# A change to a kernel

A Trainium2 kernel in Tile for eight cores. Each change is traced through the code before it is run; then its result is given, and at the end why.

## The reference

~~~python
import jax, jax.numpy as jnp
from jax import lax
import numpy as np
D_MODEL = 1024
BATCH = 1
SEQ = 1024
DEPTH = 1
CHUNK = 64
Q_BLOCK = 128
POOL_WIDTH = D_MODEL // 2
POOL_WINDOWS = (2, 4, 8, 16)
N_POOL_GROUPS = len(POOL_WINDOWS)
POOL_GROUP = POOL_WIDTH // N_POOL_GROUPS
SB_HEAD_DIM = 64
SB_HEADS = (D_MODEL // 2) // SB_HEAD_DIM
SB_WIDTH = SB_HEADS * SB_HEAD_DIM
IN_WIDTH = POOL_WIDTH + 3 * SB_WIDTH
N_BRANCHES = 2
D_FF = 4 * D_MODEL
RMS_EPS = 1e-6
kernel_name = "hybrid_pool_stickbreak_block"
def rmsnorm(x, gain):
    xf = x.astype(jnp.float32)
    y = xf * lax.rsqrt(jnp.mean(xf * xf, axis=-1, keepdims=True) + RMS_EPS)
    return (y * gain.astype(jnp.float32)).astype(x.dtype)
def multiscale_pool(u, w_pool_mix, pool_scale):
    S = u.shape[1]
    uf = u.astype(jnp.float32)
    cs = jnp.concatenate([jnp.zeros_like(uf[:, :1]), jnp.cumsum(uf, axis=1)], axis=1)
    hi = jnp.arange(S) + 1
    outs = []
    for g, w in enumerate(POOL_WINDOWS):
        c0, c1 = g * POOL_GROUP, (g + 1) * POOL_GROUP
        lo = jnp.maximum(hi - w, 0)
        csg = cs[:, :, c0:c1]
        win_sum = csg[:, hi] - csg[:, lo]
        count = (hi - lo).astype(jnp.float32)[None, :, None]
        pooled = win_sum / count - uf[:, :, c0:c1]
        outs.append(jnp.einsum('bsc,cd->bsd', pooled.astype(u.dtype), w_pool_mix[g]))
    y = jnp.concatenate(outs, axis=-1)
    return y * pool_scale
def stick_breaking_attention(q, k, v):
    S = q.shape[2]
    scale = SB_HEAD_DIM ** -0.5
    outs = []
    for blk in range(S // Q_BLOCK):
        t0, t1 = blk * Q_BLOCK, (blk + 1) * Q_BLOCK
        qb, kb, vb = q[:, :, t0:t1], k[:, :, :t1], v[:, :, :t1]
        z = jnp.einsum('bhqd,bhkd->bhqk', qb, kb).astype(jnp.float32) * scale
        mask = jnp.arange(t1)[None, :] < jnp.arange(t0, t1)[:, None]
        log_1mb = jnp.where(mask, jax.nn.log_sigmoid(-z), 0.0)
        tail = lax.cumsum(log_1mb, axis=3, reverse=True) - log_1mb
        attn = jnp.where(mask, jnp.exp(jax.nn.log_sigmoid(z) + tail), 0.0)
        outs.append(jnp.einsum('bhqk,bhkd->bhqd', attn.astype(vb.dtype), vb))
    return jnp.concatenate(outs, axis=2)
def setup_float32(seed: int = 0) -> dict:
    key = jax.random.key(0)
    ks = jax.random.split(key, 20)
    f32 = jnp.float32
    nrm = lambda k, shape, fan_in: jax.random.normal(k, shape, f32) * (fan_in ** -0.5)
    gain = lambda k, n: 1.0 + 0.02 * jax.random.normal(k, (n,), f32)
    return {
        "x": jax.random.normal(ks[0], (BATCH, SEQ, D_MODEL), f32),
        "g_pre_mix": gain(ks[1], D_MODEL),
        "w_in": nrm(ks[2], (D_MODEL, IN_WIDTH), D_MODEL),
        "w_pool_mix": nrm(ks[3], (N_POOL_GROUPS, POOL_GROUP, POOL_GROUP), POOL_GROUP),
        "pool_scale": gain(ks[4], POOL_WIDTH),
        "w_br_pool": nrm(ks[5], (POOL_WIDTH, D_MODEL), POOL_WIDTH),
        "w_br_sb": nrm(ks[6], (SB_WIDTH, D_MODEL), SB_WIDTH),
        "w_gate": nrm(ks[7], (D_MODEL, N_BRANCHES * D_MODEL), D_MODEL),
        "b_gate": 0.01 * jax.random.normal(ks[8], (N_BRANCHES * D_MODEL,), f32),
        "w_out": nrm(ks[9], (D_MODEL, D_MODEL), D_MODEL),
        "g_post_mix": gain(ks[10], D_MODEL),
        "g_pre_mlp": gain(ks[11], D_MODEL),
        "w_up": nrm(ks[12], (D_MODEL, D_FF), D_MODEL),
        "w_down": nrm(ks[13], (D_FF, D_MODEL), D_FF),
        "g_post_mlp": gain(ks[14], D_MODEL),
    }
def reference_float32(x, g_pre_mix, w_in, w_pool_mix, pool_scale, w_br_pool, w_br_sb,
              w_gate, b_gate, w_out, g_post_mix, g_pre_mlp, w_up, w_down, g_post_mlp):
    B, S, _ = x.shape
    for _layer in range(DEPTH):
        h = rmsnorm(x, g_pre_mix)
        proj = jnp.einsum('bsd,de->bse', h, w_in)
        u_pool = proj[..., :POOL_WIDTH]
        qkv = proj[..., POOL_WIDTH:].reshape(B, S, 3, SB_HEADS, SB_HEAD_DIM)
        q, k, v = (jnp.transpose(qkv[:, :, i], (0, 2, 1, 3)) for i in range(3))
        y_pool = jnp.einsum('bsc,cd->bsd', multiscale_pool(u_pool, w_pool_mix, pool_scale), w_br_pool)
        o_sb = stick_breaking_attention(q, k, v)
        o_sb = jnp.transpose(o_sb, (0, 2, 1, 3)).reshape(B, S, SB_WIDTH)
        y_sb = jnp.einsum('bsc,cd->bsd', o_sb, w_br_sb)
        gates = jax.nn.sigmoid(jnp.einsum('bsd,de->bse', h, w_gate) + b_gate)
        merged = gates[..., :D_MODEL] * y_pool + gates[..., D_MODEL:] * y_sb
        mix = jnp.einsum('bsd,de->bse', merged, w_out)
        x = x + rmsnorm(mix, g_post_mix)
        h2 = rmsnorm(x, g_pre_mlp)
        a = jnp.square(jax.nn.relu(jnp.einsum('bsd,df->bsf', h2, w_up)))
        ff = jnp.einsum('bsf,fd->bsd', a, w_down)
        x = x + rmsnorm(ff, g_post_mlp)
    return x
_drawn_inputs = setup_float32
def setup_float32(seed=0):
    import zlib
    import numpy as np
    out = dict(_drawn_inputs(seed))
    spreads = {}
    factors = {'g_pre_mix': 3.071,
     'pool_scale': 13.29,
     'b_gate': 23.428,
     'g_post_mix': 10.557,
     'g_pre_mlp': 37.414,
     'g_post_mlp': 60.537}
    for name, (base, spread) in spreads.items():
        noise = np.random.default_rng([zlib.crc32(name.encode()), seed]).standard_normal(out[name].shape)
        drawn = base * np.exp(spread * noise) if base else spread * noise
        out[name] = __import__('jax').numpy.asarray(drawn.astype(out[name].dtype))
    for name, factor in factors.items():
        out[name] = (out[name] * factor).astype(out[name].dtype)
    return out
def setup_inputs():
    return {k: jnp.asarray(v).astype(jnp.bfloat16) for k, v in setup_float32(0).items()}
def reference(**inputs):
    out = reference_float32(**{k: v.astype(jnp.float32) for k, v in inputs.items()})
    return jax.tree.map(lambda v: v.astype(jnp.bfloat16), out)
~~~

## The kernel

This version passes the check below.

~~~python
import functools
import ml_dtypes
import numpy as np
from concourse import bass, mybir
from concourse.libnrt import (
    TRN2_NUM_CORES_PER_NODE,
    PhysicalAddress,
    get_dma_mask_from_physical,
    logical_to_physical_core_id,
)
from concourse.kernels.custom_comms.operand import DstId, remote_transfer
BF = mybir.dt.bfloat16
FH = mybir.dt.float16
F32 = mybir.dt.float32
FR = mybir.dt.float32r
ACT = mybir.ActivationFunctionType
ALU = mybir.AluOpType
GROUPS = [list(range(8))]
NODE = TRN2_NUM_CORES_PER_NODE
EPS = 1e-6
WINDOWS = (2, 4, 8, 16)
def input_shard_spec():
    return {
        "w_up": (None, "hbm"),
        "w_down": ("hbm", None),
    }
@functools.cache
def _phys(node_id_4):
    return [logical_to_physical_core_id(lg, node_id_4, trn_type="TRN2") for lg in range(NODE)]
def _peers(arm):
    lg = arm.logical
    base = lg - lg % 8
    return _phys(arm.node_id_4)[base:base + 8], lg % 8
def _pick(mask, n, taken):
    es = [e for e in range(16) if (mask & ~taken) >> e & 1][:n]
    assert len(es) == n
    return sum(1 << e for e in es)
@functools.cache
def _spread(me, peers):
    masks = {p: get_dma_mask_from_physical(me, p) for p in peers}
    cross = 0xFFFF
    for m in masks.values():
        cross &= m
    out, taken = {}, 0
    for p in sorted(peers, key=lambda p: bin(masks[p]).count("1")):
        m = masks[p]
        if bin(m).count("1") == 16:
            m = m & ~cross
        out[p] = _pick(m, 2, taken)
        taken |= out[p]
    return out
@functools.cache
def _pair_plan(node_id_4):
    phys_of = [logical_to_physical_core_id(lg, node_id_4, trn_type="TRN2") for lg in range(NODE)]
    out = {}
    for lg, ps in enumerate(phys_of):
        pd = phys_of[lg ^ 1]
        out[ps] = (pd, get_dma_mask_from_physical(ps, pd))
    return out
def _bands():
    t = np.arange(128)
    d = t[None, :] - t[:, None]
    tab = np.zeros((8, 128, 3, 128), np.float32)
    for c in range(8):
        w = WINDOWS[c // 2]
        eye = (d == 0).astype(np.float32)
        near = ((d >= 0) & (d < w)).astype(np.float32)
        tab[c, :, 0] = near / w - eye
        tab[c, :, 1] = ((d + 128 < w) & (d + 128 >= 0)) / w
        tab[c, :, 2] = near / np.minimum(t + 1, w)[None, :] - eye
    return tab.astype(np.float16)
def kernel(tc, ins, outs):
    nc = tc.nc
    x2 = ins["x"][0]
    out = outs[0][0]
    eye = np.eye(128)
    ki, qi = np.arange(128)[:, None], np.arange(128)[None, :]
    c_id16 = nc.inline_tensor(eye.astype(np.float16), name="c_id16")
    cb = np.stack([eye, np.where(ki < qi, 0.0, -1e30)], 1).astype(ml_dtypes.bfloat16)
    c_b = nc.inline_tensor(np.ascontiguousarray(cb), name="c_b")
    tri = np.stack([-(ki >= qi).astype(np.float32), -np.ones((128, 128), np.float32)], 1)
    c_tri = nc.inline_tensor(np.ascontiguousarray(tri), name="c_tri")
    c_band = nc.inline_tensor(_bands(), name="c_band")
    sp = nc.sync.partition_id()
    POOL = [mybir.EngineType.Pool]
    with (
        tc.sbuf_pool(name="const", bufs=1) as cp,
        tc.sbuf_pool(name="wts", bufs=1) as wp,
        tc.sbuf_pool(name="work", bufs=1) as wk,
        tc.sbuf_pool(name="rg", bufs=1) as rg,
        tc.tile_pool(name="psA", bufs=4, space=bass.MemoryType.PSUM) as psA,
        tc.tile_pool(name="psG", bufs=2, space=bass.MemoryType.PSUM) as psG,
        tc.tile_pool(name="psT", bufs=2, space=bass.MemoryType.PSUM) as psT,
    ):
        class Region:
            def __init__(self, base, size):
                self.base, self.size, self.at, self.tags = base, size, base, {}
            def tile(self, shape, dt, name, tag=None, bufs=1):
                n = int(np.prod(shape[1:])) * (2 if dt in (BF, FH) else 4)
                n = (n + 31) // 32 * 32
                if tag in self.tags:
                    off = self.tags[tag]
                else:
                    off = self.at
                    self.at += n * bufs
                    assert self.at <= self.base + self.size, (name, self.at - self.base, self.size)
                    if tag:
                        self.tags[tag] = off
                kw = dict(tag=tag) if tag else {}
                return rg.tile(list(shape), dt, name=name, offset=off, bufs=bufs, **kw)
            def again(self):
                return Region(self.base, self.size)
        KB = 1024
        early = Region(0, 48 * KB)
        attn = Region(48 * KB, 40 * KB)
        gate = Region(88 * KB, 32 * KB)
        def ps(dt=F32, shape=(128, 512)):
            return psA.tile(list(shape), dt, name="ps", tag="ps")
        def pg_(dt=F32, shape=(128, 512)):
            return psG.tile(list(shape), dt, name="pg", tag="pg")
        def psacc(dt=F32, shape=(128, 512)):
            return psT.tile(list(shape), dt, name="acc", tag="acc")
        cbt = cp.tile([128, 2, 128], BF, name="cbt")
        nc.scalar.dma_start(out=cbt[:], in_=c_b[:, :, :])
        idb, mask = cbt[:, 0, :], cbt[:, 1, :]
        xb = []
        wraw = early.tile([128, 8, 256], BF, name="wraw")
        for r in range(8):
            t = early.tile([128, 1024], BF, name=f"xb{r}")
            nc.sync.dma_start(out=t[:], in_=x2[r * 128:(r + 1) * 128, :])
            xb.append(t)
            if r == 3:
                for i in range(4):
                    off = sp * 64 + (0 if i == 3 else 512 * (i + 1))
                    nc.sync.dma_start(
                        out=wraw[:, :, i * 64:(i + 1) * 64],
                        in_=ins["w_in"][:, bass.ds(off, 64)].rearrange("(k p) c -> p k c", p=128),
                    )
                gpre = cp.tile([128, 8], BF, name="gpre")
                nc.scalar.dma_start(out=gpre[:], in_=ins["g_pre_mix"][:].rearrange("(k p) -> p k", p=128))
        xo = wk.tile([128, 1024], BF, name="xo")
        nc.sync.dma_start(out=xo[:], in_=x2[bass.ds(sp * 128, 128), :])
        id16 = cp.tile([128, 128], FH, name="id16")
        nc.scalar.dma_start(out=id16[:], in_=c_id16[:, :])
        trit = cp.tile([128, 2, 128], FR, name="trit")
        nc.scalar.dma_start(out=trit[:].bitcast(F32), in_=c_tri[:, :, :])
        band = cp.tile([128, 3, 128], FH, name="band")
        nc.sync.dma_start(out=band[:], in_=c_band[bass.ds(sp, 1)].rearrange("o p a b -> p (o a) b"))
        wg = gate.tile([128, 8, 2048], BF, name="wg")
        for i in range(4):
            nc.sync.dma_start(
                out=wg[:, :, i * 512:(i + 1) * 512],
                in_=ins["w_gate"][:, i * 512:(i + 1) * 512].rearrange("(k p) c -> p k c", p=128),
            )
        bg = cp.tile([128, 16], BF, name="bg")
        nc.sync.dma_start(out=bg[:], in_=ins["b_gate"][:].rearrange("(m p) -> p m", p=128))
        wmix = wp.tile([128, 4, 128], BF, name="wmix")
        nc.sync.dma_start(out=wmix[:], in_=ins["w_pool_mix"][:, :, :].rearrange("g p d -> p g d"))
        psc = cp.tile([128, 4], BF, name="psc")
        nc.sync.dma_start(out=psc[:], in_=ins["pool_scale"][:].rearrange("(g p) -> p g", p=128))
        wbp = wp.tile([128, 4, 1024], BF, name="wbp")
        nc.sync.dma_start(out=wbp[:], in_=ins["w_br_pool"][:, :].rearrange("(g p) d -> p g d", p=128))
        wbs = wp.tile([128, 4, 1024], BF, name="wbs")
        nc.sync.dma_start(out=wbs[:], in_=ins["w_br_sb"][:, :].rearrange("(g p) d -> p g d", p=128))
        wo = wp.tile([128, 8, 1024], BF, name="wo")
        nc.sync.dma_start(out=wo[:], in_=ins["w_out"][:, :].rearrange("(k p) d -> p k d", p=128))
        gpm = cp.tile([128, 1024], BF, name="gpm")
        nc.sync.dma_start(out=gpm[:], in_=ins["g_post_mix"][:].partition_broadcast(128))
        gpl = cp.tile([128, 8], BF, name="gpl")
        nc.sync.dma_start(out=gpl[:], in_=ins["g_pre_mlp"][:].rearrange("(k p) -> p k", p=128))
        gpo = cp.tile([128, 1024], BF, name="gpo")
        nc.sync.dma_start(out=gpo[:], in_=ins["g_post_mlp"][:].partition_broadcast(128))
        qT = wk.tile([128, 1024], FH, name="qT")
        kT = wk.tile([128, 1024], FH, name="kT")
        nc.gpsimd.memset(qT[64:128, :], 0.0)
        nc.gpsimd.memset(kT[64:128, :], 0.0)
        nhalf = cp.tile([128, 8], F32, name="nhalf")
        nc.gpsimd.memset(nhalf[:], -0.5)
        ones = cp.tile([128, 128], FH, name="ones")
        nc.gpsimd.memset(ones[:], 1.0)
        epsc = cp.tile([128, 2], F32, name="epsc")
        nc.gpsimd.memset(epsc[:, 0:1], EPS)
        nc.gpsimd.memset(epsc[:, 1:2], float(np.log(0.5)))
        def pool_rsqrt(ss, r, m, scale, w):
            nc.gpsimd.tensor_scalar(out=m, in0=ss, scalar1=scale, scalar2=EPS, op0=ALU.mult, op1=ALU.add)
            nc.gpsimd.tensor_tensor(out=r, in0=m, in1=nhalf[:, 0:w], op=ALU.pow)
        def exchange(dst, body, total, sem=0):
            with tc.collective(replica_groups=GROUPS, shared_outs=[dst], sems=2) as cc:
                passed = cc.remote_sem_update_broadcast(cc.sems[1]).ins
                for arm in tc.SwitchCoreId(POOL, n=2 * NODE):
                    body(cc, arm)
                if total is not None:
                    cc.wait_inc(cc.sems[0], total, acquire=[dst])
                cc.wait_inc(cc.sems[1], passed.remote_sem_inc(), acquire=[dst])
        def all_to_all(dst, src):
            def body(cc, arm):
                peers, me = _peers(arm)
                eng = _spread(int(arm) % NODE, tuple(peers))
                lo = 64 * (me % 2)
                cc.remote_dma_fused([
                    remote_transfer(dst_ids=[DstId(rid=arm.pa.rid, pnc=PhysicalAddress.from_phys(p).pnc)],
                                    dma_engine_mask=eng[p], remote_sem=cc.sems[0].sem,
                                    src=src[:, s, :], dst=dst[lo:lo + 64, me // 2, :])
                    for s, p in enumerate(peers)
                ])
            exchange(dst[:], body, 16)
        def pair_send(dst, src):
            def body(cc, arm):
                pd, msk = _pair_plan(arm.node_id_4)[int(arm) % NODE]
                assert msk == 0xFFFF
                cc.remote_dma_fused([
                    remote_transfer(dst_ids=[DstId(rid=arm.pa.rid, pnc=PhysicalAddress.from_phys(pd).pnc)],
                                    dma_engine_mask=msk, remote_sem=cc.sems[0].sem, src=src, dst=dst)
                ])
            exchange(dst, body, 16)
        gpre32 = cp.tile([128, 8], F32, name="gpre32")
        nc.gpsimd.tensor_copy(out=gpre32[:], in_=gpre[:])
        wi = early.tile([128, 8, 256], FH, name="wi")
        for k in range(8):
            nc.gpsimd.tensor_scalar(out=wi[:, k, :], in0=wraw[:, k, :], scalar1=gpre32[:, k:k + 1], scalar2=None, op0=ALU.mult)
        hT = early.tile([128, 8, 1024], BF, name="hT")
        ssx = cp.tile([128, 8], F32, name="ssx")
        msx = cp.tile([128, 8], F32, name="msx")
        rsx = cp.tile([128, 8], F32, name="rsx")
        rb = attn.tile([128, 1024], F32, name="rb")
        vu = wk.tile([128, 8, 128], FH, name="vu")
        op = wk.tile([128, 8, 128], FH, name="op")
        def squares(r, eng):
            junk = early.tile([128, 1024], BF, name="junk", tag="junk", bufs=2)
            src = xb[r] if r < 8 else xo
            dst = ssx[:, r:r + 1] if r < 8 else sso[:]
            if eng == "a":
                nc.scalar.activation(out=junk[:], in_=src[:], func=ACT.Square, accum_out=dst)
            else:
                nc.vector.scalar_tensor_tensor(out=junk[:], in0=src[:], scalar=1.0, in1=src[:], op0=ALU.mult, op1=ALU.mult, accum_out=dst)
        def flip(r):
            pt = pg_(BF, (128, 8, 128))
            for k in range(8):
                nc.tensor.transpose(pt[:, k, :], xb[r][:, k * 128:(k + 1) * 128], idb)
            nc.vector.tensor_copy(out=hT[:, :, r * 128:(r + 1) * 128], in_=pt[:])
        for h in range(2):
            hs = slice(h * 512, (h + 1) * 512)
            for r in range(4 * h, 4 * h + 4):
                flip(r)
                squares(r, "v" if r in (2, 6) else "a")
            r4 = slice(4 * h, 4 * h + 4)
            pool_rsqrt(ssx[:, r4], rsx[:, r4], msx[:, r4], 1.0 / 1024, 4)
            pq = ps()
            for k in range(8):
                nc.tensor.matmul(pq[:], lhsT=wi[:, k, 0:128], rhs=hT[:, k, hs], start=(k == 0), stop=(k == 7))
            dg = early.tile([128, 4, 128], FH, name="dg", tag="dg", bufs=2)
            for r in range(4):
                nc.vector.tensor_scalar(out=dg[:, r, :], in0=id16[:], scalar1=rsx[:, 4 * h + r:4 * h + r + 1], scalar2=None, op0=ALU.mult)
            prb = ps()
            nc.tensor.matmul(prb[:], lhsT=ones[:], rhs=dg[:].rearrange("p a b -> p (a b)"), start=True, stop=True)
            nc.scalar.copy(out=rb[:, hs], in_=prb[:])
            nc.vector.scalar_tensor_tensor(out=qT[0:64, hs], in0=pq[0:64, :], scalar=0.125, in1=rb[0:64, hs], op0=ALU.mult, op1=ALU.mult)
            nc.vector.tensor_tensor(out=kT[0:64, hs], in0=pq[64:128, :], in1=rb[64:128, hs], op=ALU.mult)
            pv = ps(F32, (128, 4, 128))
            for r in range(4):
                rr = 4 * h + r
                for k in range(8):
                    nc.tensor.matmul(pv[:, r, :], lhsT=hT[:, k, rr * 128:(rr + 1) * 128], rhs=wi[:, k, 128:256], start=(k == 0), stop=(k == 7))
            nc.vector.tensor_tensor(out=vu[:, r4, :], in0=pv[:], in1=rsx[:, r4].unsqueeze(2).to_broadcast([128, 4, 128]), op=ALU.mult)
        for h in range(2):
            pp = ps(F32, (128, 4, 128))
            for r in range(4):
                b = 4 * h + r
                nc.tensor.matmul(pp[:, r, :], lhsT=vu[:, b, :], rhs=band[:, 2 if b == 0 else 0, :], start=True, stop=(b == 0))
                if b:
                    nc.tensor.matmul(pp[:, r, :], lhsT=vu[:, b - 1, :], rhs=band[:, 1, :], start=False, stop=True)
            nc.vector.tensor_copy(out=op[64:128, 4 * h:4 * h + 4, :], in_=pp[64:128])
        poR = wk.tile([128, 4, 128], FH, name="poR")
        all_to_all(poR, op[64:128])
        sso = cp.tile([128, 1], F32, name="sso")
        mso = cp.tile([128, 1], F32, name="mso")
        rso = cp.tile([128, 1], F32, name="rso")
        squares(8, "v")
        pool_rsqrt(sso[:], rso[:], mso[:], 1.0 / 1024, 1)
        hn = early.tile([128, 1024], FH, name="hn")
        nc.gpsimd.tensor_scalar(out=hn[:], in0=xo[:], scalar1=rso[:], scalar2=None, op0=ALU.mult)
        hTo = wk.tile([128, 8, 128], FH, name="hTo")
        pt = pg_(FH, (128, 8, 128))
        for k in range(8):
            nc.tensor.transpose(pt[:, k, :], hn[:, k * 128:(k + 1) * 128], id16[:])
        nc.vector.tensor_tensor(out=hTo[:], in0=pt[:], in1=gpre32[:].unsqueeze(2).to_broadcast([128, 8, 128]), op=ALU.mult)
        def zmat(pz, j, q0, n, diag, last):
            nc.tensor.matmul(pz[:, 0:n], lhsT=kT[:, j * 128:(j + 1) * 128], rhs=qT[:, q0:q0 + n], start=True, stop=False if (diag or not last) else True, skip_group_check=True)
            if diag:
                nc.tensor.matmul(pz[:, 0:128], lhsT=idb, rhs=mask, start=False, stop=last, skip_group_check=True)
        blocks = []
        for h in range(2):
            for j in range(4 * h + 3, -1, -1):
                q0 = max(128 * j, 512 * h)
                blocks.append((h, j, q0, 512 * (h + 1) - q0, j >= 4 * h))
        L, S = {}, {}
        for h, j, q0, n, diag in blocks:
            pz = ps()
            zmat(pz, j, q0, n, diag, True)
            lp = attn.tile([128, n], FR, name=f"L{h}_{j}")
            nc.scalar.activation(out=lp[:], in_=pz[:, 0:n], func=ACT.Softplus)
            L[h, j] = lp
            if j > 0:
                fresh = 128 if diag else 0
                if n == fresh:
                    S[h, j] = lp
                    continue
                s = attn.tile([128, n], FR, name=f"S{h}_{j}")
                if fresh:
                    nc.vector.tensor_copy(out=s[:, 0:128], in_=lp[:, 0:128].bitcast(F32))
                prev = S[h, j + 1]
                nc.vector.tensor_tensor(out=s[:, fresh:n], in0=lp[:, fresh:n].bitcast(F32), in1=prev[:, :].bitcast(F32), op=ALU.add)
                S[h, j] = s
        for h in range(2):
            po = psacc()
            nj = 4 * h + 4
            for j in range(nj):
                q0 = max(128 * j, 512 * h)
                n = 512 * (h + 1) - q0
                diag = j >= 4 * h
                pz = ps()
                zmat(pz, j, q0, n, diag, False)
                lastblk = j == nj - 1
                nc.tensor.matmul(pz[:, 0:n], lhsT=trit[:, 0, :], rhs=L[h, j][:], start=False, stop=lastblk, skip_group_check=True)
                if not lastblk:
                    fresh = 128 if diag else 0
                    nc.tensor.matmul(pz[:, fresh:n], lhsT=trit[:, 1, :], rhs=S[h, j + 1][:], start=False, stop=True, skip_group_check=True)
                at = attn.tile([128, 512], FH, name="at", tag="at", bufs=4)
                nc.scalar.activation(out=at[:, 0:n], in_=pz[:, 0:n], func=ACT.Exp)
                c0 = q0 - 512 * h
                nc.tensor.matmul(po[:, c0:512], lhsT=vu[:, j, :], rhs=at[:, 0:n], start=(j == 0), stop=lastblk, skip_group_check=True)
            nc.vector.tensor_copy(out=op[0:64, 4 * h:4 * h + 4, :], in_=po[0:64, :].rearrange("p (a b) -> p a b", a=4))
        oR = wk.tile([128, 4, 128], FH, name="oR")
        all_to_all(oR, op[0:64])
        bg32 = cp.tile([128, 16], F32, name="bg32")
        nc.gpsimd.tensor_copy(out=bg32[:], in_=bg[:])
        psc32 = cp.tile([128, 4], F32, name="psc32")
        nc.gpsimd.tensor_copy(out=psc32[:], in_=psc[:])
        gpl32 = cp.tile([128, 8], F32, name="gpl32")
        nc.gpsimd.tensor_copy(out=gpl32[:], in_=gpl[:])
        tg = wk.tile([128, 16, 128], F32, name="tg")
        for c in range(4):
            sl = slice(c * 4, (c + 1) * 4)
            pg = pg_(F32, (128, 4, 128))
            for m in range(4):
                mm = c * 4 + m
                for k in range(8):
                    nc.tensor.matmul(pg[:, m, :], lhsT=wg[:, k, mm * 128:(mm + 1) * 128], rhs=hTo[:, k, :], start=(k == 0), stop=(k == 7))
            nc.vector.tensor_tensor(out=tg[:, sl, :], in0=pg[:], in1=bg32[:, sl].unsqueeze(2).to_broadcast([128, 4, 128]), op=ALU.add)
            tanh = nc.scalar.activation(out=tg[:, sl, :], in_=tg[:, sl, :], func=ACT.Tanh, scale=0.5)
        early2 = early.again()
        gate2 = gate.again()
        attn2 = attn.again()
        wu = early2.tile([128, 8, 2048], FH, name="wu")
        for i in range(4):
            nc.sync.dma_start(
                out=wu[:, 2 * i:2 * i + 2, :].bitcast(BF),
                in_=ins["w_up"][i * 256:(i + 1) * 256, :].rearrange("(k p) c -> p k c", p=128),
            )
        wd = attn2.tile([128, 16, 1024], BF, name="wd")
        for i in range(4):
            nc.sync.dma_start(
                out=wd[:, i * 4:(i + 1) * 4, :],
                in_=ins["w_down"][i * 512:(i + 1) * 512, :].rearrange("(k p) c -> p k c", p=128),
            )
        pm = pg_(F32, (128, 4, 128))
        for g in range(4):
            nc.tensor.matmul(pm[:, g, :], lhsT=wmix[:, g, :], rhs=poR[:, g, :], start=True, stop=True)
        ym = wk.tile([128, 4, 128], FH, name="ym")
        nc.vector.tensor_tensor(out=ym[:], in0=pm[:], in1=psc32[:].unsqueeze(2).to_broadcast([128, 4, 128]), op=ALU.mult)
        mp = wk.tile([128, 8, 128], F32, name="mp")
        for c in range(2):
            py = pg_(F32, (128, 4, 128))
            for m in range(4):
                mm = c * 4 + m
                for g in range(4):
                    nc.tensor.matmul(py[:, m, :], lhsT=wbp[:, g, mm * 128:(mm + 1) * 128], rhs=ym[:, g, :], start=(g == 0), stop=(g == 3))
            sl = slice(c * 4, (c + 1) * 4)
            nc.vector.scalar_tensor_tensor(out=mp[:, sl, :], in0=tg[:, sl, :], scalar=1.0, in1=py[:], op0=ALU.add, op1=ALU.mult)
        mT = wk.tile([128, 8, 128], FH, name="mT")
        ms = early2.tile([128, 8, 128], F32, name="ms")
        for c in range(2):
            py = ps(F32, (128, 4, 128))
            for m in range(4):
                mm = c * 4 + m
                for g in range(4):
                    nc.tensor.matmul(py[:, m, :], lhsT=wbs[:, g, mm * 128:(mm + 1) * 128], rhs=oR[:, g, :], start=(g == 0), stop=(g == 3))
            sl = slice(c * 4, (c + 1) * 4)
            nc.vector.scalar_tensor_tensor(out=ms[:, sl, :], in0=tg[:, 8 + c * 4:8 + (c + 1) * 4, :], scalar=1.0, in1=py[:], op0=ALU.add, op1=ALU.mult)
            nc.vector.tensor_tensor(out=mT[:, sl, :], in0=ms[:, sl, :], in1=mp[:, sl, :], op=ALU.add)
        pmx = [psacc(), psacc()]
        for n in range(2):
            for m in range(8):
                nc.tensor.matmul(pmx[n][:], lhsT=mT[:, m, :], rhs=wo[:, m, n * 512:(n + 1) * 512], start=(m == 0), stop=(m == 7))
        stat = cp.tile([128, 16], F32, name="stat")
        def sq(i, p):
            jk = gate2.tile([128, 512], F32, name="jk", tag="jk", bufs=2)
            nc.scalar.activation(out=jk[:], in_=p, func=ACT.Square, accum_out=stat[:, i:i + 1])
        tm = gate2.tile([128, 1024], F32, name="tm")
        x1h = gate2.tile([128, 1024], FH, name="x1h")
        x1 = gate2.tile([128, 1024], F32, name="x1")
        for n in range(2):
            sl = slice(n * 512, (n + 1) * 512)
            sq(n, pmx[n][:])
            nc.vector.tensor_tensor(out=tm[:, sl], in0=pmx[n][:], in1=gpm[:, sl], op=ALU.mult)
        nc.vector.tensor_tensor(out=stat[:, 2:3], in0=stat[:, 0:1], in1=stat[:, 1:2], op=ALU.add)
        nc.scalar.activation(out=stat[:, 3:4], in_=stat[:, 2:3], func=ACT.Ln, scale=0.25 / 1024, bias=epsc[:, 0:1])
        nc.scalar.activation(out=stat[:, 4:5], in_=stat[:, 3:4], func=ACT.Exp, scale=-0.5, bias=epsc[:, 1:2])
        h2T = gate2.tile([128, 8, 128], FH, name="h2T")
        for n in range(2):
            sl = slice(n * 512, (n + 1) * 512)
            nc.vector.scalar_tensor_tensor(out=x1h[:, sl], in0=tm[:, sl], scalar=stat[:, 4:5], in1=xo[:, sl], op0=ALU.mult, op1=ALU.add)
            pt = pg_(FH, (128, 4, 128))
            for k in range(4):
                nc.tensor.transpose(pt[:, k, :], x1h[:, (4 * n + k) * 128:(4 * n + k + 1) * 128], id16[:])
            if n == 0:
                nc.scalar.copy(out=h2T[:, 0:4, :], in_=pt[:])
            else:
                nc.vector.tensor_copy(out=h2T[:, 4:8, :], in_=pt[:])
        h2P = gate2.tile([128, 8, 128], FH, name="h2P")
        pair_send(h2P[:], h2T[:])
        for n in range(2):
            sl = slice(n * 512, (n + 1) * 512)
            nc.vector.scalar_tensor_tensor(out=x1[:, sl], in0=tm[:, sl], scalar=stat[:, 4:5], in1=xo[:, sl], op0=ALU.mult, op1=ALU.add)
            sq(5 + n, x1[:, sl])
        nc.vector.tensor_tensor(out=stat[:, 7:8], in0=stat[:, 5:6], in1=stat[:, 6:7], op=ALU.add)
        nc.scalar.activation(out=stat[:, 8:9], in_=stat[:, 7:8], func=ACT.Ln, scale=1.0 / 1024, bias=epsc[:, 0:1])
        nc.scalar.activation(out=stat[:, 9:10], in_=stat[:, 8:9], func=ACT.Exp, scale=-2.0)
        nc.vector.tensor_scalar(out=stat[:, 9:10], in0=stat[:, 9:10], scalar1=1.0 / 1024, scalar2=None, op0=ALU.mult)
        nc.vector.tensor_scalar(out=stat[:, 10:11], in0=stat[:, 8:9], scalar1=-1.0, scalar2=None, op0=ALU.mult)
        for k in range(8):
            nc.vector.tensor_scalar(out=wu[:, k, :], in0=wu[:, k, :].bitcast(BF), scalar1=gpl32[:, k:k + 1], scalar2=None, op0=ALU.mult)
        aT = gate2.tile([128, 2, 16, 128], BF, name="aT")
        for w, src in ((0, h2T), (1, h2P)):
            for c in range(4):
                pa_ = ps(F32, (128, 4, 128))
                for m in range(4):
                    mm = c * 4 + m
                    for k in range(8):
                        nc.tensor.matmul(pa_[:, m, :], lhsT=wu[:, k, mm * 128:(mm + 1) * 128], rhs=src[:, k, :], start=(k == 0), stop=(k == 7))
                ar = early2.tile([128, 4, 128], F32, name="ar", tag="ar", bufs=2)
                nc.scalar.activation(out=ar[:], in_=pa_[:], func=ACT.Relu)
                nc.vector.tensor_tensor(out=aT[:, w, c * 4:(c + 1) * 4, :], in0=ar[:], in1=ar[:], op=ALU.mult)
        snd = early2.tile([128, 1024], F32, name="snd")
        rcv = attn2.tile([128, 1024], F32, name="rcv")
        ff = wk.tile([128, 1024], F32, name="ff")
        t2 = wk.tile([128, 1024], F32, name="t2")
        for w in (1, 0):
            for n in range(2):
                sl = slice(n * 512, (n + 1) * 512)
                p = psacc()
                for m in range(16):
                    nc.tensor.matmul(p[:], lhsT=aT[:, w, m, :], rhs=wd[:, m, sl], start=(m == 0), stop=(m == 15))
                if w == 1:
                    nc.vector.tensor_copy(out=snd[:, sl], in_=p[:])
                else:
                    nc.vector.tensor_tensor(out=ff[:, sl], in0=p[:], in1=rcv[:, sl], op=ALU.add)
                    sq(11 + n, ff[:, sl])
                    nc.vector.tensor_tensor(out=t2[:, sl], in0=ff[:, sl], in1=gpo[:, sl], op=ALU.mult)
            if w == 1:
                pair_send(rcv[:], snd[:])
        nc.vector.tensor_tensor(out=stat[:, 13:14], in0=stat[:, 11:12], in1=stat[:, 12:13], op=ALU.add)
        nc.scalar.activation(out=stat[:, 14:15], in_=stat[:, 13:14], func=ACT.Ln, scale=stat[:, 9:10], bias=epsc[:, 0:1])
        nc.scalar.activation(out=stat[:, 15:16], in_=stat[:, 14:15], func=ACT.Exp, scale=-0.5, bias=stat[:, 10:11])
        every = early.again().tile([128, 8, 1024], BF, name="every")
        res = wk.tile([128, 1024], BF, name="res")
        for n in range(2):
            sl = slice(n * 512, (n + 1) * 512)
            nc.vector.scalar_tensor_tensor(out=res[:, sl], in0=t2[:, sl], scalar=stat[:, 15:16], in1=x1[:, sl], op0=ALU.mult, op1=ALU.add)
        with tc.collective(replica_groups=GROUPS, shared_outs=[every[:]], sems=1) as cc:
            inc = cc.remote_dma_broadcast_einops(every[:], res[:], remote_sem=cc.sems[0], repeat="R p f -> S p R f")
            cc.wait_inc(cc.sems[0], inc, acquire=[every[:]])
        nc.sync.dma_start(out=out.rearrange("(r p) f -> p r f", p=128), in_=every[:])
~~~

## The check

Each version is built for the chip and then run in the instruction-level simulator with its race detector on. The run must end, and the outputs must be finite and agree with the reference within bounds. A version can fail by a data race, a semaphore race, a deadlock, NaN or inf, wrong values, a read of memory that it has not written, or a refusal by the build. The simulator fills memory that was never written with NaN and refuses most reads of bytes that still belong to an earlier tile. Tile gives a tile its slot at its first write; tiles of one tag take their slots in the order in which the code first writes them, while other ready work may be reordered; a deadlock over slots is found when the kernel is built. The race detector takes semaphore waits and drains, with what follows from them, as order. Queue order serves between TensorE's matmuls and transposes, except in the row-tile case below; on another engine it does not order a compute instruction's write after an earlier compute instruction's read, whatever the distance. It also counts as data races, when nothing orders them, two engines on one PSUM bank and 32-partition quadrant, reads included; two matmuls from different row tiles of one tiling mode into one bank and quadrant; and two Pool instructions in which different Q7 cores both read or both write the same 16 partitions, the cores being counted from each operand's start partition. A wait on an engine's compute instruction covers its earlier compute instructions. Most reads of SBUF or PSUM bytes last written under another tensor's name are refused, padding included.

## Change 1, to the kernel above

~~~diff
--- before.py
+++ after.py
@@ -123,51 +123,59 @@
         cbt = cp.tile([128, 2, 128], BF, name="cbt")
         nc.scalar.dma_start(out=cbt[:], in_=c_b[:, :, :])
         idb, mask = cbt[:, 0, :], cbt[:, 1, :]
+        gpre = cp.tile([128, 8], BF, name="gpre")
+        nc.scalar.dma_start(out=gpre[:], in_=ins["g_pre_mix"][:].rearrange("(k p) -> p k", p=128))
+        id16 = cp.tile([128, 128], FH, name="id16")
+        nc.scalar.dma_start(out=id16[:], in_=c_id16[:, :])
         xb = []
         wraw = early.tile([128, 8, 256], BF, name="wraw")
         for r in range(8):
             t = early.tile([128, 1024], BF, name=f"xb{r}")
             nc.sync.dma_start(out=t[:], in_=x2[r * 128:(r + 1) * 128, :])
             xb.append(t)
-            if r == 3:
+            if r == 1:
                 for i in range(4):
                     off = sp * 64 + (0 if i == 3 else 512 * (i + 1))
                     nc.sync.dma_start(
                         out=wraw[:, :, i * 64:(i + 1) * 64],
                         in_=ins["w_in"][:, bass.ds(off, 64)].rearrange("(k p) c -> p k c", p=128),
                     )
-                gpre = cp.tile([128, 8], BF, name="gpre")
-                nc.scalar.dma_start(out=gpre[:], in_=ins["g_pre_mix"][:].rearrange("(k p) -> p k", p=128))
         xo = wk.tile([128, 1024], BF, name="xo")
         nc.sync.dma_start(out=xo[:], in_=x2[bass.ds(sp * 128, 128), :])
-        id16 = cp.tile([128, 128], FH, name="id16")
-        nc.scalar.dma_start(out=id16[:], in_=c_id16[:, :])
         trit = cp.tile([128, 2, 128], FR, name="trit")
-        nc.scalar.dma_start(out=trit[:].bitcast(F32), in_=c_tri[:, :, :])
+        nc.sync.dma_start(out=trit[:].bitcast(F32), in_=c_tri[:, :, :])
         band = cp.tile([128, 3, 128], FH, name="band")
         nc.sync.dma_start(out=band[:], in_=c_band[bass.ds(sp, 1)].rearrange("o p a b -> p (o a) b"))
-        wg = gate.tile([128, 8, 2048], BF, name="wg")
-        for i in range(4):
-            nc.sync.dma_start(
-                out=wg[:, :, i * 512:(i + 1) * 512],
-                in_=ins["w_gate"][:, i * 512:(i + 1) * 512].rearrange("(k p) c -> p k c", p=128),
-            )
         bg = cp.tile([128, 16], BF, name="bg")
         nc.sync.dma_start(out=bg[:], in_=ins["b_gate"][:].rearrange("(m p) -> p m", p=128))
+        psc = cp.tile([128, 4], BF, name="psc")
+        nc.sync.dma_start(out=psc[:], in_=ins["pool_scale"][:].rearrange("(g p) -> p g", p=128))
+        gpl = cp.tile([128, 8], BF, name="gpl")
+        nc.sync.dma_start(out=gpl[:], in_=ins["g_pre_mlp"][:].rearrange("(k p) -> p k", p=128))
+        wg = gate.tile([128, 8, 2048], BF, name="wg")
+        for i in range(8):
+            nc.sync.dma_start(
+                out=wg[:, :, i * 256:(i + 1) * 256],
+                in_=ins["w_gate"][:, i * 256:(i + 1) * 256].rearrange("(k p) c -> p k c", p=128),
+            )
         wmix = wp.tile([128, 4, 128], BF, name="wmix")
         nc.sync.dma_start(out=wmix[:], in_=ins["w_pool_mix"][:, :, :].rearrange("g p d -> p g d"))
-        psc = cp.tile([128, 4], BF, name="psc")
-        nc.sync.dma_start(out=psc[:], in_=ins["pool_scale"][:].rearrange("(g p) -> p g", p=128))
+        def rows(tile, src, n, per):
+            out_ = []
+            for i in range(0, n, per):
+                d = nc.sync.dma_start(
+                    out=tile[:, i:i + per, :], in_=src[i * 128:(i + per) * 128, :].rearrange("(k p) c -> p k c", p=128)
+                )
+                out_.append(d)
+            return out_
         wbp = wp.tile([128, 4, 1024], BF, name="wbp")
-        nc.sync.dma_start(out=wbp[:], in_=ins["w_br_pool"][:, :].rearrange("(g p) d -> p g d", p=128))
+        rows(wbp, ins["w_br_pool"], 4, 2)
         wbs = wp.tile([128, 4, 1024], BF, name="wbs")
-        nc.sync.dma_start(out=wbs[:], in_=ins["w_br_sb"][:, :].rearrange("(g p) d -> p g d", p=128))
+        rows(wbs, ins["w_br_sb"], 4, 2)
         wo = wp.tile([128, 8, 1024], BF, name="wo")
-        nc.sync.dma_start(out=wo[:], in_=ins["w_out"][:, :].rearrange("(k p) d -> p k d", p=128))
+        rows(wo, ins["w_out"], 8, 2)
         gpm = cp.tile([128, 1024], BF, name="gpm")
         nc.sync.dma_start(out=gpm[:], in_=ins["g_post_mix"][:].partition_broadcast(128))
-        gpl = cp.tile([128, 8], BF, name="gpl")
-        nc.sync.dma_start(out=gpl[:], in_=ins["g_pre_mlp"][:].rearrange("(k p) -> p k", p=128))
         gpo = cp.tile([128, 1024], BF, name="gpo")
         nc.sync.dma_start(out=gpo[:], in_=ins["g_post_mlp"][:].partition_broadcast(128))
         qT = wk.tile([128, 1024], FH, name="qT")
@@ -215,9 +223,13 @@
             exchange(dst, body, 16)
         gpre32 = cp.tile([128, 8], F32, name="gpre32")
         nc.gpsimd.tensor_copy(out=gpre32[:], in_=gpre[:])
+        bg32 = cp.tile([128, 16], F32, name="bg32")
+        psc32 = cp.tile([128, 4], F32, name="psc32")
+        gpl32 = cp.tile([128, 8], F32, name="gpl32")
+        nc.scalar.preload_act_table_set("softplus")
         wi = early.tile([128, 8, 256], FH, name="wi")
         for k in range(8):
-            nc.gpsimd.tensor_scalar(out=wi[:, k, :], in0=wraw[:, k, :], scalar1=gpre32[:, k:k + 1], scalar2=None, op0=ALU.mult)
+            nc.vector.tensor_scalar(out=wi[:, k, :], in0=wraw[:, k, :], scalar1=gpre32[:, k:k + 1], scalar2=None, op0=ALU.mult)
         hT = early.tile([128, 8, 1024], BF, name="hT")
         ssx = cp.tile([128, 8], F32, name="ssx")
         msx = cp.tile([128, 8], F32, name="msx")
@@ -238,30 +250,34 @@
             for k in range(8):
                 nc.tensor.transpose(pt[:, k, :], xb[r][:, k * 128:(k + 1) * 128], idb)
             nc.vector.tensor_copy(out=hT[:, :, r * 128:(r + 1) * 128], in_=pt[:])
-        for h in range(2):
-            hs = slice(h * 512, (h + 1) * 512)
-            for r in range(4 * h, 4 * h + 4):
-                flip(r)
-                squares(r, "v" if r in (2, 6) else "a")
-            r4 = slice(4 * h, 4 * h + 4)
-            pool_rsqrt(ssx[:, r4], rsx[:, r4], msx[:, r4], 1.0 / 1024, 4)
-            pq = ps()
+        def project(g):
+            cs, r2 = slice(g * 256, (g + 1) * 256), slice(2 * g, 2 * g + 2)
+            pool_rsqrt(ssx[:, r2], rsx[:, r2], msx[:, r2], 1.0 / 1024, 2)
+            pq = ps(F32, (128, 256))
             for k in range(8):
-                nc.tensor.matmul(pq[:], lhsT=wi[:, k, 0:128], rhs=hT[:, k, hs], start=(k == 0), stop=(k == 7))
-            dg = early.tile([128, 4, 128], FH, name="dg", tag="dg", bufs=2)
-            for r in range(4):
-                nc.vector.tensor_scalar(out=dg[:, r, :], in0=id16[:], scalar1=rsx[:, 4 * h + r:4 * h + r + 1], scalar2=None, op0=ALU.mult)
-            prb = ps()
+                nc.tensor.matmul(pq[:], lhsT=wi[:, k, 0:128], rhs=hT[:, k, cs], start=(k == 0), stop=(k == 7))
+            dg = early.tile([128, 2, 128], FH, name="dg", tag="dg", bufs=2)
+            for r in range(2):
+                nc.vector.tensor_scalar(out=dg[:, r, :], in0=id16[:], scalar1=rsx[:, 2 * g + r:2 * g + r + 1], scalar2=None, op0=ALU.mult)
+            prb = ps(F32, (128, 256))
             nc.tensor.matmul(prb[:], lhsT=ones[:], rhs=dg[:].rearrange("p a b -> p (a b)"), start=True, stop=True)
-            nc.scalar.copy(out=rb[:, hs], in_=prb[:])
-            nc.vector.scalar_tensor_tensor(out=qT[0:64, hs], in0=pq[0:64, :], scalar=0.125, in1=rb[0:64, hs], op0=ALU.mult, op1=ALU.mult)
-            nc.vector.tensor_tensor(out=kT[0:64, hs], in0=pq[64:128, :], in1=rb[64:128, hs], op=ALU.mult)
-            pv = ps(F32, (128, 4, 128))
-            for r in range(4):
-                rr = 4 * h + r
+            nc.scalar.copy(out=rb[:, cs], in_=prb[:])
+            nc.vector.scalar_tensor_tensor(out=qT[0:64, cs], in0=pq[0:64, :], scalar=0.125, in1=rb[0:64, cs], op0=ALU.mult, op1=ALU.mult)
+            nc.vector.tensor_tensor(out=kT[0:64, cs], in0=pq[64:128, :], in1=rb[64:128, cs], op=ALU.mult)
+            pv = ps(F32, (128, 2, 128))
+            for r in range(2):
+                rr = 2 * g + r
                 for k in range(8):
                     nc.tensor.matmul(pv[:, r, :], lhsT=hT[:, k, rr * 128:(rr + 1) * 128], rhs=wi[:, k, 128:256], start=(k == 0), stop=(k == 7))
-            nc.vector.tensor_tensor(out=vu[:, r4, :], in0=pv[:], in1=rsx[:, r4].unsqueeze(2).to_broadcast([128, 4, 128]), op=ALU.mult)
+            nc.vector.tensor_tensor(out=vu[:, r2, :], in0=pv[:], in1=rsx[:, r2].unsqueeze(2).to_broadcast([128, 2, 128]), op=ALU.mult)
+        for g in range(4):
+            for r in (2 * g, 2 * g + 1):
+                flip(r)
+                squares(r, "a")
+            project(g)
+        nc.gpsimd.tensor_copy(out=bg32[:], in_=bg[:])
+        nc.gpsimd.tensor_copy(out=psc32[:], in_=psc[:])
+        nc.gpsimd.tensor_copy(out=gpl32[:], in_=gpl[:])
         for h in range(2):
             pp = ps(F32, (128, 4, 128))
             for r in range(4):
@@ -275,10 +291,10 @@
         sso = cp.tile([128, 1], F32, name="sso")
         mso = cp.tile([128, 1], F32, name="mso")
         rso = cp.tile([128, 1], F32, name="rso")
-        squares(8, "v")
+        squares(8, "a")
         pool_rsqrt(sso[:], rso[:], mso[:], 1.0 / 1024, 1)
         hn = early.tile([128, 1024], FH, name="hn")
-        nc.gpsimd.tensor_scalar(out=hn[:], in0=xo[:], scalar1=rso[:], scalar2=None, op0=ALU.mult)
+        nc.vector.tensor_scalar(out=hn[:], in0=xo[:], scalar1=rso[:], scalar2=None, op0=ALU.mult)
         hTo = wk.tile([128, 8, 128], FH, name="hTo")
         pt = pg_(FH, (128, 8, 128))
         for k in range(8):
@@ -332,12 +348,6 @@
             nc.vector.tensor_copy(out=op[0:64, 4 * h:4 * h + 4, :], in_=po[0:64, :].rearrange("p (a b) -> p a b", a=4))
         oR = wk.tile([128, 4, 128], FH, name="oR")
         all_to_all(oR, op[0:64])
-        bg32 = cp.tile([128, 16], F32, name="bg32")
-        nc.gpsimd.tensor_copy(out=bg32[:], in_=bg[:])
-        psc32 = cp.tile([128, 4], F32, name="psc32")
-        nc.gpsimd.tensor_copy(out=psc32[:], in_=psc[:])
-        gpl32 = cp.tile([128, 8], F32, name="gpl32")
-        nc.gpsimd.tensor_copy(out=gpl32[:], in_=gpl[:])
         tg = wk.tile([128, 16, 128], F32, name="tg")
         for c in range(4):
             sl = slice(c * 4, (c + 1) * 4)
@@ -348,21 +358,22 @@
                     nc.tensor.matmul(pg[:, m, :], lhsT=wg[:, k, mm * 128:(mm + 1) * 128], rhs=hTo[:, k, :], start=(k == 0), stop=(k == 7))
             nc.vector.tensor_tensor(out=tg[:, sl, :], in0=pg[:], in1=bg32[:, sl].unsqueeze(2).to_broadcast([128, 4, 128]), op=ALU.add)
             tanh = nc.scalar.activation(out=tg[:, sl, :], in_=tg[:, sl, :], func=ACT.Tanh, scale=0.5)
+        order = mybir.DependencyInfo(mybir.DependencyClass.NoSync, mybir.DependencyReason.DATA)
+        table = nc.scalar.preload_act_table_set("natural_log_exp_and_others")
+        tc.add_manual_dep(table.ins, tanh.ins.name, order, reason="after the last tanh")
         early2 = early.again()
         gate2 = gate.again()
         attn2 = attn.again()
+        arrived = cp.tile([1, 1], FH, name="arrived")
+        gatekeeper = nc.gpsimd.tensor_copy(out=arrived[:], in_=oR[0:1, 0, 0:1])
         wu = early2.tile([128, 8, 2048], FH, name="wu")
-        for i in range(4):
-            nc.sync.dma_start(
-                out=wu[:, 2 * i:2 * i + 2, :].bitcast(BF),
-                in_=ins["w_up"][i * 256:(i + 1) * 256, :].rearrange("(k p) c -> p k c", p=128),
-            )
         wd = attn2.tile([128, 16, 1024], BF, name="wd")
-        for i in range(4):
-            nc.sync.dma_start(
-                out=wd[:, i * 4:(i + 1) * 4, :],
-                in_=ins["w_down"][i * 512:(i + 1) * 512, :].rearrange("(k p) c -> p k c", p=128),
-            )
+        held = []
+        for i in range(8):
+            held.append(nc.sync.dma_start(out=wu[:, i, :].bitcast(BF), in_=ins["w_up"][i * 128:(i + 1) * 128, :]))
+        held += rows(wd, ins["w_down"], 16, 2)
+        for d in held:
+            tc.add_manual_dep(d.ins, gatekeeper.ins.name, mybir.DependencyInfo(mybir.DependencyClass.Sync, mybir.DependencyReason.DATA), reason="after the exchange")
         pm = pg_(F32, (128, 4, 128))
         for g in range(4):
             nc.tensor.matmul(pm[:, g, :], lhsT=wmix[:, g, :], rhs=poR[:, g, :], start=True, stop=True)
@@ -395,28 +406,27 @@
         stat = cp.tile([128, 16], F32, name="stat")
         def sq(i, p):
             jk = gate2.tile([128, 512], F32, name="jk", tag="jk", bufs=2)
-            nc.scalar.activation(out=jk[:], in_=p, func=ACT.Square, accum_out=stat[:, i:i + 1])
-        tm = gate2.tile([128, 1024], F32, name="tm")
-        x1h = gate2.tile([128, 1024], FH, name="x1h")
+            a = nc.scalar.activation(out=jk[:], in_=p, func=ACT.Square, accum_out=stat[:, i:i + 1])
+            tc.add_manual_dep(a.ins, table.ins.name, order, reason="table first")
+        tm = gate2.tile([128, 1024], FH, name="tm")
         x1 = gate2.tile([128, 1024], F32, name="x1")
+        h2T = gate2.tile([128, 8, 128], FH, name="h2T")
+        dgs = gate2.tile([128, 128], FH, name="dgs")
         for n in range(2):
             sl = slice(n * 512, (n + 1) * 512)
             sq(n, pmx[n][:])
             nc.vector.tensor_tensor(out=tm[:, sl], in0=pmx[n][:], in1=gpm[:, sl], op=ALU.mult)
+        hps = [pg_(F32, (128, 4, 128)) for n in range(2)]
+        for k in range(8):
+            nc.tensor.matmul(hps[k // 4][:, k % 4, :], lhsT=xo[:, k * 128:(k + 1) * 128], rhs=idb, start=True, stop=False, skip_group_check=True)
         nc.vector.tensor_tensor(out=stat[:, 2:3], in0=stat[:, 0:1], in1=stat[:, 1:2], op=ALU.add)
         nc.scalar.activation(out=stat[:, 3:4], in_=stat[:, 2:3], func=ACT.Ln, scale=0.25 / 1024, bias=epsc[:, 0:1])
         nc.scalar.activation(out=stat[:, 4:5], in_=stat[:, 3:4], func=ACT.Exp, scale=-0.5, bias=epsc[:, 1:2])
-        h2T = gate2.tile([128, 8, 128], FH, name="h2T")
-        for n in range(2):
-            sl = slice(n * 512, (n + 1) * 512)
-            nc.vector.scalar_tensor_tensor(out=x1h[:, sl], in0=tm[:, sl], scalar=stat[:, 4:5], in1=xo[:, sl], op0=ALU.mult, op1=ALU.add)
-            pt = pg_(FH, (128, 4, 128))
-            for k in range(4):
-                nc.tensor.transpose(pt[:, k, :], x1h[:, (4 * n + k) * 128:(4 * n + k + 1) * 128], id16[:])
-            if n == 0:
-                nc.scalar.copy(out=h2T[:, 0:4, :], in_=pt[:])
-            else:
-                nc.vector.tensor_copy(out=h2T[:, 4:8, :], in_=pt[:])
+        nc.vector.tensor_scalar(out=dgs[:], in0=id16[:], scalar1=stat[:, 4:5], scalar2=None, op0=ALU.mult)
+        for k in range(8):
+            nc.tensor.matmul(hps[k // 4][:, k % 4, :], lhsT=tm[:, k * 128:(k + 1) * 128], rhs=dgs[:], start=False, stop=True, skip_group_check=True)
+        nc.scalar.copy(out=h2T[:, 0:4, :], in_=hps[0][:])
+        nc.vector.tensor_copy(out=h2T[:, 4:8, :], in_=hps[1][:])
         h2P = gate2.tile([128, 8, 128], FH, name="h2P")
         pair_send(h2P[:], h2T[:])
         for n in range(2):
@@ -443,8 +453,11 @@
                 nc.vector.tensor_tensor(out=aT[:, w, c * 4:(c + 1) * 4, :], in0=ar[:], in1=ar[:], op=ALU.mult)
         snd = early2.tile([128, 1024], F32, name="snd")
         rcv = attn2.tile([128, 1024], F32, name="rcv")
-        ff = wk.tile([128, 1024], F32, name="ff")
-        t2 = wk.tile([128, 1024], F32, name="t2")
+        ff = gate2.tile([128, 1024], F32, name="ff")
+        halves = [wk.tile([128, 8, 512], BF, name=f"half{n}") for n in range(2)]
+        for h in halves:
+            nc.gpsimd.memset(h[:], 0.0)
+        t2 = gate2.tile([128, 1024], F32, name="t2")
         for w in (1, 0):
             for n in range(2):
                 sl = slice(n * 512, (n + 1) * 512)
@@ -462,12 +475,27 @@
         nc.vector.tensor_tensor(out=stat[:, 13:14], in0=stat[:, 11:12], in1=stat[:, 12:13], op=ALU.add)
         nc.scalar.activation(out=stat[:, 14:15], in_=stat[:, 13:14], func=ACT.Ln, scale=stat[:, 9:10], bias=epsc[:, 0:1])
         nc.scalar.activation(out=stat[:, 15:16], in_=stat[:, 14:15], func=ACT.Exp, scale=-0.5, bias=stat[:, 10:11])
-        every = early.again().tile([128, 8, 1024], BF, name="every")
         res = wk.tile([128, 1024], BF, name="res")
         for n in range(2):
             sl = slice(n * 512, (n + 1) * 512)
             nc.vector.scalar_tensor_tensor(out=res[:, sl], in0=t2[:, sl], scalar=stat[:, 15:16], in1=x1[:, sl], op0=ALU.mult, op1=ALU.add)
-        with tc.collective(replica_groups=GROUPS, shared_outs=[every[:]], sems=1) as cc:
-            inc = cc.remote_dma_broadcast_einops(every[:], res[:], remote_sem=cc.sems[0], repeat="R p f -> S p R f")
-            cc.wait_inc(cc.sems[0], inc, acquire=[every[:]])
-        nc.sync.dma_start(out=out.rearrange("(r p) f -> p r f", p=128), in_=every[:])
+        with tc.collective(replica_groups=GROUPS, shared_outs=[h[:] for h in halves], sems=3) as cc:
+            passed = cc.remote_sem_update_broadcast(cc.sems[2]).ins
+            for n in range(2):
+                for arm in tc.SwitchCoreId(POOL, n=2 * NODE):
+                    peers, me = _peers(arm)
+                    if me:
+                        cc.remote_dma_fused([
+                            remote_transfer(dst_ids=[DstId(rid=arm.pa.rid, pnc=PhysicalAddress.from_phys(peers[0]).pnc)],
+                                            dma_engine_mask=get_dma_mask_from_physical(peers[me], peers[0]), remote_sem=cc.sems[n].sem,
+                                            src=res[:, n * 512:(n + 1) * 512], dst=halves[n][:, me, :])
+                        ])
+                    else:
+                        got = sum(bin(get_dma_mask_from_physical(p, peers[0])).count("1") for p in peers[1:])
+                        cc.wait_inc(cc.sems[n], got, acquire=[halves[n][:]])
+            cc.wait_inc(cc.sems[2], passed.remote_sem_inc(), acquire=[h[:] for h in halves])
+        view = out.rearrange("(r p) f -> p r f", p=128)
+        nc.scalar.dma_start(out=out[0:128, :], in_=res[:])
+        for n in range(2):
+            sl = slice(n * 512, (n + 1) * 512)
+            nc.sync.dma_start(out=view[:, 1:8, sl], in_=halves[n][:, 1:8, :])
~~~

### Trace

1. The hunks in diff order:
   - Loads: `gpre` and `id16` move up, `trit` moves to the sync queue, and `w_gate` and the weights are split into smaller DMAs.
   - `bg32`, `psc32` and `gpl32` are allocated early and written after projection. A `softplus` table preload is added, and the `wi` scaling moves to Vector.
   - Projection runs in four groups of 256 columns, with `pq`, `prb` and `pv` under tag `ps`.
   - `squares` is all on Scalar, and `hn` moves to Vector.
   - A log/exp table preload is ordered after `tanh`. `gatekeeper` reads `oR`, and the `wu`/`wd` loads depend on it.
   - `tm` becomes FH, and `x1h` with its transposes is removed. `hps` (two `pg` banks) accumulates `xo` against `idb`, then `tm` against `dgs`.
   - `ff` and `t2` move to `gate2`. `halves` (2 × 8 KiB) is added in `wk`.
   - The final broadcast becomes a gather to core 0 on three semaphores, followed by output DMAs.

2. Are all bytes of the split loads written? `wg` takes i = 0..7 at 256 columns, from 0:256 through 768:1024 to 1792:2048, all 2048. `rows(wbp, …, 4, 2)` takes i = 0, 2, giving rows 0:256 and 256:512. `wo` takes i = 0, 2, 4, 6 and ends at row 1024. `wd` takes i = 0..14 and ends at row 2048. `wu` takes eight blocks of 128 rows. Coverage is complete.

3. Projection by hand:
   - g = 0 uses `cs` 0:256 and `r2` 0:2; g = 2 uses 512:768 and 4:6; g = 3 uses 768:1024 and 6:8. `flip(r)` for both rows precedes `project(g)`, so `hT`'s columns are written.
   - Each `pv[:, r, :]` group runs k = 0..7 to its end before the next start in that bank. The next start clears bits of a finished sum only and leaves its data, which closes that worry.
   - `pq`, `prb` and `pv` are three allocations in four slots, each read by its own group's Vector or Scalar work, so no cycle forms.
   - Vector's `tensor_scalar` for `wi` and `hn` takes SBUF operands and an F32 pointer scalar starting at partition 0, which is legal.

4. Does the space fit?
   - `early`: `wraw` 4 + `xb` 16 + `wi` 4 + `hT` 16 + `junk` 4 + `dg` 1 + `hn` 2 = 47 KiB of 48.
   - `gate2`: `jk` 4096 + `tm` 2048 + `x1` 4096 + `h2T` 2048 + `dgs` 256 + `h2P` 2048 + `aT` 8192 + `ff` 4096 + `t2` 4096 = 30976 bytes of 32768.
   - Whole SBUF: `rg` 122880, `wp` 33792, `wk` 48128 (with `halves` 16384 and without `ff` and `t2`), and `cp` about 7552 with 32-byte padding. The sum is 212352, against about 208 KiB (about 212,800). It fits by about 450 bytes.

5. Can the held loads deadlock? `gatekeeper` copies `oR[0:1, 0, 0:1]`, so it follows the second exchange. That exchange needs `op[0:64]`, produced from attention with no use of `wu` or `wd`. The dependency points from each DMA back to an earlier instruction, so there is no cycle. `arrived` is only written. The overlays on `early` and `attn` still carry their own release waits.

6. Final gather, counts and bytes:
   - For n = 0, core `me` = 1 writes `halves[0][:, 1, :]`, core 4 writes index 4 and core 7 index 7. The same holds for n = 1 on its own semaphore.
   - `got` sums the mask popcounts of those seven senders. The popcount rule agrees with the kernel's existing totals: 8 peers × 2 engines = 16, and one 16-engine mask = 16.
   - Core 0 therefore waits for the full count per half.
   - Could a remote write precede the memset of `halves`? `halves` is in `shared_outs`, and `passed` is the readiness handshake that the earlier exchanges use.
   - On other cores indices 1..7 hold the memset zeros, so the store reads written bytes. Their `out` copies are incomplete. Whether those copies are compared is not shown, so the verdict does not use it.
   - The `out[0:128]` store and the `view[:, 1:8, sl]` stores hit disjoint rows.

7. Now `hps`, whose partial sums stay open across two loops. The first loop is `nc.tensor.matmul(hps[k // 4][:, k % 4, :], lhsT=xo[...], rhs=idb, start=True, stop=False, skip_group_check=True)`. Each product is 128 features by 128 tokens in fp32, 512 bytes per partition, so four fill one 2 KiB bank. Operands match in dtype: BF with BF, then FH `tm` with FH `dgs`. The algebra is right as intended: `xo` transposed plus `tm` transposed times the token scale.

8. Do four starts in one bank disturb each other? The Trainium skill's page "PSUM — Partial Sum Buffer" states that a first-in-group matmul clears the written bits of the whole 2 KiB bank over the quadrants it writes, keeping the data, and then sets the bits of its own columns.
   - k = 0: writes columns 0:128 of bank 0 and sets their bits.
   - k = 1: clears the bank's bits, then sets 128:256. Columns 0:128 keep data with clear bits.
   - k = 2: leaves only 256:384 set.
   - k = 3: leaves only 384:512 set.
   - k = 4..7 repeat this in bank 1, and only k = 7 keeps its bits.

9. The second loop uses `start=False, stop=True`. At k = 0 the bits of 0:128 are clear, so the product of `tm` and `dgs` overwrites the `xo` part. The same happens at k = 1, 2, 4, 5 and 6. Only k = 3 and k = 7 add. TensorE keeps matmuls in program order and nothing writes between the loops, so this holds on every schedule. `skip_group_check=True` removes a group check and does not alter the bits.

10. How large is the error? `h2T` lacks `xo` in six of eight feature blocks. `xo` has spread about 1, and the other term about 10.6 (`g_post_mix` factor 10.557). Those blocks are off by about 9 percent. They go through `pair_send`, `wu`, Relu and squaring into `ff`, while `x1` and its statistics keep `xo`. The last normalisation multiplies by a gain near 60, so the output carries a relative error near ten percent, finite and well beyond bf16 rounding. `tm` in FH, in the hundreds, stays below the fp16 range and adds no inf.

11. Remaining: `sq` takes a same-engine ordering on `table`, written before it. `stat[:, 4:5]` is written before `dgs` reads it. The `hps` evacuations, one bank each on Scalar and Vector, touch different banks.

12. Weighing: no race, cycle, missing write or overflow follows from the printed lines. The narrowest closure is the margin of about 450 bytes. The lost partial sums in `hps` are certain on every schedule. The forecast is finite but wrong values, with the only real doubt being the width of the bounds.

Verdict before the run: it gives wrong values (chance of passing: 6 in 100).

### Result

The version gave wrong values.

~~~text
AssertionError: relative error 9.912267e-02 > 2e-2
assert 0.09912266796669 < 0.02
~~~

## Trying a fix

Steps 8 to 10 found this fault. The relative error 9.912267e-02, against the bound 2e-2, fits step 10's estimate. The repair must leave every `hps` column's written bit set before the `dgs` loop, so only the first matmul of each bank may start.

~~~diff
--- before.py
+++ after.py
@@ -419,5 +419,5 @@
         hps = [pg_(F32, (128, 4, 128)) for n in range(2)]
         for k in range(8):
-            nc.tensor.matmul(hps[k // 4][:, k % 4, :], lhsT=xo[:, k * 128:(k + 1) * 128], rhs=idb, start=True, stop=False, skip_group_check=True)
+            nc.tensor.matmul(hps[k // 4][:, k % 4, :], lhsT=xo[:, k * 128:(k + 1) * 128], rhs=idb, start=(k % 4 == 0), stop=False, skip_group_check=True)
         nc.vector.tensor_tensor(out=stat[:, 2:3], in0=stat[:, 0:1], in1=stat[:, 1:2], op=ALU.add)
         nc.scalar.activation(out=stat[:, 3:4], in_=stat[:, 2:3], func=ACT.Ln, scale=0.25 / 1024, bias=epsc[:, 0:1])
~~~

At k = 0 and k = 4 the bank's bits are cleared. The next three matmuls overwrite their clear columns and set their bits, so all eight `dgs` products add. This relies on queue order within each bank, which program order gives. No space, slot or count changes. FH rounding of `tm` and `dgs` is far below 2e-2. A second value fault hidden in the new gather is the small remaining risk. Chance of passing: 93 in 100.

The patched version passed the check.

The run confirms that all four open sums now survive in each bank (the patched version was not run on a chip). The patch cures the fault and gives up no overlap and no part of the change. "must leave every `hps` column's written bit set" and "only the first matmul of each bank may start" hold for this loop order: issuing each `dgs` matmul directly after its `xo` matmul would permit eight starts, but would hold `xo`'s products after the first in each bank back until `dgs` is ready.

## Why change 1 failed

A matmul that starts a group clears the written bits of its whole 2 KiB bank over the quadrants it writes. The next matmul without a start overwrites wherever a bit is clear. The rule comes from the Trainium skill's page "PSUM — Partial Sum Buffer" and was measured on trn2. Before the change nothing stayed open here: Vector added `xo` in SBUF, and `x1h` was then transposed.

On a chip. The same wrong numbers would come, with no error (not run).

The trace in hindsight. Steps 8 and 9 decided it, by tracking the bits per k through both loops, and they hold. The recounts of step 4 hold too: `early` 47 KiB, `gate2` 30976 bytes, `wk` 48128, `cp` 7552, total 212352, with about 450 bytes spare. Step 10's "in the hundreds" for `tm` and "near ten percent" for the output were estimates; the message confirms the second. The patched version changes one `hps` line. Its pass therefore settles, for this check, the doubts of steps 4, 5 and 6: the space, the held loads, the gather, and the incomplete `out` copies on cores other than 0, which do not fail the check. Step 6 gives the wrong reason why no remote write precedes the memset of `halves`. The wait on `passed` is announced after the sends, executes nothing there, and holds this core's later uses of `halves`, not a sender; a sender is held by the ready signals that the collective gives its peers for `shared_outs`. The trace named no second fault, and the run showed none.

To carry over. When an accumulation is split into two loops over several column groups of one PSUM bank, list the written bits after each `start=True`. Only the first matmul issued in that bank and quadrant may carry it while the sums stay open.
